# A change to a kernel

A Trainium2 kernel in raw Bass. Each change is traced through the code before it is run; then its result is given, and at the end why.

## The inputs

From the reference program:

~~~python
D_MODEL = 1024
BATCH = 1
SEQ = 256
DEPTH = 1
HEAD_DIM = 64
N_DIFF_HEADS = D_MODEL // HEAD_DIM // 2
DIFF_QK_DIM = HEAD_DIM // 2
N_DIL_HEADS = D_MODEL // HEAD_DIM // 2
N_HEADS_TOTAL = N_DIFF_HEADS + N_DIL_HEADS
MIX_WIDTH = N_HEADS_TOTAL * HEAD_DIM
DIL_PATTERNS = ((128, 1), (512, 4), (2048, 16))
Q_BLOCK = 128
N_EXPERTS = 32
TOP_K = 4
D_FF = D_MODEL
SWIGLU_LIMIT = 7.0
SWIGLU_ALPHA = 1.702
MOE_BLOCK = 256
NORM_EPS = 1e-5
DIFF_Q_COLS = N_DIFF_HEADS * 2 * DIFF_QK_DIM
DIFF_K_COLS = N_DIFF_HEADS * 2 * DIFF_QK_DIM
DIFF_V_COLS = N_DIFF_HEADS * HEAD_DIM
DIL_Q_COLS = N_DIL_HEADS * HEAD_DIM
DIL_K_COLS = N_DIL_HEADS * HEAD_DIM
DIL_V_COLS = N_DIL_HEADS * HEAD_DIM
IN_COLS = DIFF_Q_COLS + DIFF_K_COLS + DIFF_V_COLS + DIL_Q_COLS + DIL_K_COLS + DIL_V_COLS
kernel_name = "hybrid_diffattn_dilated_moe_block"
_drawn_inputs = setup_inputs
def setup_inputs(seed: int = 0) -> dict:
    key = jax.random.key(seed)
    ks = jax.random.split(key, 18)
    f32 = jnp.float32
    nrm = lambda k, shape, scale: jax.random.normal(k, shape, f32) * scale
    return {
        "x": nrm(ks[0], (BATCH, SEQ, D_MODEL), 1.0),
        "attn_norm_w": 1.0 + nrm(ks[1], (DEPTH, D_MODEL), 0.02),
        "w_in": nrm(ks[2], (DEPTH, D_MODEL, IN_COLS), D_MODEL ** -0.5),
        "diff_lambda_q1": nrm(ks[3], (DEPTH, DIFF_QK_DIM), 0.1),
        "diff_lambda_k1": nrm(ks[4], (DEPTH, DIFF_QK_DIM), 0.1),
        "diff_lambda_q2": nrm(ks[5], (DEPTH, DIFF_QK_DIM), 0.1),
        "diff_lambda_k2": nrm(ks[6], (DEPTH, DIFF_QK_DIM), 0.1),
        "diff_subln_w": 1.0 + nrm(ks[7], (DEPTH, HEAD_DIM), 0.02),
        "w_out": nrm(ks[8], (DEPTH, MIX_WIDTH, D_MODEL), MIX_WIDTH ** -0.5),
        "ffn_norm_w": 1.0 + nrm(ks[9], (DEPTH, D_MODEL), 0.02),
        "router_w": nrm(ks[10], (DEPTH, D_MODEL, N_EXPERTS), D_MODEL ** -0.5),
        "router_b": nrm(ks[11], (DEPTH, N_EXPERTS), 0.01),
        "w_gate_up": nrm(ks[12], (DEPTH, N_EXPERTS, D_MODEL, 2 * D_FF), D_MODEL ** -0.5),
        "b_gate_up": nrm(ks[13], (DEPTH, N_EXPERTS, 2 * D_FF), 0.01),
        "w_down": nrm(ks[14], (DEPTH, N_EXPERTS, D_FF, D_MODEL), D_FF ** -0.5),
        "b_down": nrm(ks[15], (DEPTH, N_EXPERTS, D_MODEL), 0.01),
        "final_norm_w": 1.0 + nrm(ks[16], (D_MODEL,), 0.02),
    }
def setup_inputs(seed=0):
    import zlib
    import numpy as np
    out = dict(_drawn_inputs(seed))
    spreads = {}
    factors = {'b_gate_up': 8.0, 'b_down': 8.0, 'final_norm_w': 2.858}
    for name, (base, spread) in spreads.items():
        noise = np.random.default_rng([zlib.crc32(name.encode()), seed]).standard_normal(out[name].shape)
        drawn = base * np.exp(spread * noise) if base else spread * noise
        out[name] = __import__('jax').numpy.asarray(drawn.astype(out[name].dtype))
    for name, factor in factors.items():
        out[name] = (out[name] * factor).astype(out[name].dtype)
    return out
~~~

## The kernel

This version passes the check below. Parts that the changes do not touch are left out, as marked.

~~~python
import numpy as np
import concourse.bass as bass
from concourse import mybir
from concourse.alu_op_type import AluOpType as ALU
from contextlib import ExitStack
F32 = mybir.dt.float32
I32 = mybir.dt.int32
U32 = mybir.dt.uint32
BF16 = mybir.dt.bfloat16
ACT = mybir.ActivationFunctionType
AX = mybir.AxisListType
P = 128
T, D = 256, 1024
TT = T // P
KT = D // P
HD = 64
NH = 8
DK = HD // 2
EPS = 1e-5
LAM_INIT = 0.8 - 0.6
NE, TOPK, FF = 32, 4, 1024
LIMIT, ALPHA = 7.0, 1.702
CAP = 64
PAIRS = NE // 2
ROUNDS = T // CAP
SLOPES = [2.0 ** (-8.0 * (i + 1) / (2 * NH)) for i in range(2 * NH)]
FAR = 1e30
# ... lines 28 to 33 stand in the diff
              w_gate_up, b_gate_up, w_down, b_down, final_norm_w, out):
    ctx = ExitStack()
    with ctx:
        def sb(name, shape, dt=F32):
            return ctx.enter_context(nc.sbuf_tensor(name, shape, dt))
        def sem(name):
            return ctx.enter_context(nc.semaphore(name))
        gu_ring = sb("gu_ring", [P, 2 * GUN, WS])
        dn_ring = sb("dn_ring", [P, 2 * DNN, WS])
        xres = sb("xres", [P, TT, D])
        mixed = sb("mixed", [P, 2 * WS + 2048 + 7424])
        hmix = mixed[:, 2 * WS:2 * WS + 2048].rearrange("p (a d) -> p a d", a=TT)
        shared = mixed[:, 2 * WS + 2048:2 * WS + 2048 + 7424]
        dn_odd = mixed[:, 0:4 * WS].rearrange("p (s c) -> p s c", s=4)
        dn_whole = [dn_ring[:, :, :], dn_odd]
        dn_slot = [dn_ring[:, 0:2, :], dn_ring[:, 2:4, :], dn_odd[:, 0:2, :], dn_odd[:, 2:4, :]]
        posm = sb("posm", [P, TT, 2 + NE * ROUNDS + 2])
        gates = sb("gates", [P, TT, NE + 1])
        ident = sb("ident", [P, P])
        iota = sb("iota", [P, CAP])
# ... lines 54 to 60 stand in the diff
        qkT = gu_ring[:, 13:15, :].rearrange("p s (m t) -> p (s m) t", t=T)
        vS = gu_ring[:, 15, :].rearrange("p (a c) -> p a c", a=TT)
        NB = 2 * FF + D
        dn_flat = dn_ring[:, :, :].rearrange("p s c -> p (s c)")
        bias_rows, bias_rest = dn_flat[:, 0:NB], dn_flat[:, 2 * WS:2 * WS + NB]
        def part(a, n):
            return shared[:, a:a + n]
        mixT = part(0, 2048).rearrange("p (k t) -> p k t", k=KT)
        x1T = [part(3584, 1024).rearrange("p (k t) -> p k t", k=KT)] * TT
        scores = [part(2048 + 768 * i, 768).rearrange("p (m j) -> p m j", m=2) for i in range(2)]
        probs = [part(3584 + 384 * i, 384) for i in range(2)]
        probsT = [part(4352, 384), part(2048 + 768 + 384, 384)]
        dist_diff = part(4736, 384)
        dist_dil = part(5120, 384)
        mult = part(5504, 384)
# ... lines 76 to 83 left out
        prm_rows = part(3584, P)[0:16, :]
        dist_int = part(4352, 384).bitcast(I32)
        mod_int = part(3584 + P, 384).bitcast(I32)
        sel_k = part(2048, 128).bitcast(BF16).rearrange("p (a k e) -> p a k e", a=TT, k=TOPK)
        selg_k = part(2304, 256).rearrange("p (a k e) -> p a k e", a=TT, k=TOPK)
        chosen = part(2560, TT * NE).rearrange("p (a e) -> p a e", a=TT)
        logits = part(2624, TT * NE).rearrange("p (a e) -> p a e", a=TT)
        slot0 = part(2688, TT * NE).rearrange("p (a e) -> p a e", a=TT)
        logitsT = part(3072, T)
        iota_1 = part(2848, CAP)
        iota_e = part(2752, NE)
        top_v = part(2784, 16).rearrange("p (a k) -> p a k", a=TT)
        top_i = part(2800, 16).bitcast(U32).rearrange("p (a k) -> p a k", a=TT)
        top_f = part(2816, 16).rearrange("p (a k) -> p a k", a=TT)
        top_e = part(2832, 16).rearrange("p (a k) -> p a k", a=TT)
# ... lines 99 to 104 stand in the diff
        selg = part(5504, 256).rearrange("p (a e n) -> p a e n", a=TT, e=2)
        bias_sel = [part(5760 + CAP // 2 * i, CAP // 2).bitcast(BF16) for i in range(2)]
        expert_of = part(5824, NE + 1)
        psum = ctx.enter_context(nc.psum_tensor("psum", [P, 8, 512], F32))
        bank = [psum[:, i, :] for i in range(8)]
        x_in = [sem(f"x_in{i}") for i in range(TT)]
        prm_in = sem("prm_in")
        small_in = sem("small_in")
        bias_in = sem("bias_in")
        rw_in = sem("rw_in")
        ffn_in = sem("ffn_in")
        w_in_first = [sem(f"w_in_first{i}") for i in range(2)]
# ... lines 117 to 123 stand in the diff
        dn_in = [sem(f"dn_in{i}") for i in range(4)]
        fw_in = sem("fw_in")
        gu_tail = [sem(f"gu_tail{i}") for i in range(6)]
        dn_tail = [sem(f"dn_tail{i}") for i in range(5)]
        gate_done = sem("gate_done")
        actT_rest = sem("actT_rest")
        actT_rest_done = sem("actT_rest_done")
        out_done = sem("out_done")
        pool_step = sem("pool_step")
        tables = sem("tables")
        tri_made = sem("tri_made")
        filler_made = sem("filler_made")
        dve_step = sem("dve_step")
        sq_done = sem("sq_done")
        weighted = sem("weighted")
# ... lines 139 to 199 left out
        gu_used = sem("gu_used")
        dn_used = sem("dn_used")
# ... lines 202 to 224 left out
        def _(sp):
            xv = x.rearrange(tok, p=P)
            for a in range(TT):
                sp.dma_start(xres[:, a, :], xv[:, a, :]).then_inc(x_in[a], 16)
            w_in_v = w_in.rearrange("o (k p) c -> p (o k) c", p=P)
            for k in range(2):
                sp.dma_start(gu_ring[:, 0, D * k:D * (k + 1)], w_in_v[:, k, 0:D]).then_inc(w_in_first[k], 16)
            for g in range(3):
                if g == 1:
                    for q in range(3):
                        rows = bias_rows[NE * q:NE * (q + 1), :]
                        sp.dma_start(rows[:, 0:2 * FF], b_gate_up[0, :, :]).then_inc(bias_in, 16)
                        sp.dma_start(rows[:, 2 * FF:NB], b_down[0, :, :]).then_inc(bias_in, 16)
                    for i, v in enumerate((lq1, lk1, lq2, lk2)):
                        sp.dma_start(lam_rows[:, i, :], v.broadcast_to([P, DK])).then_inc(small_in, 16)
                    sp.dma_start(rb[:, :], router_b.broadcast_to([P, NE])).then_inc(small_in, 16)
                for q in range(g == 0, 4):
                    s = 4 * g + q
                    sp.dma_start(gu_ring[:, s, :].rearrange("p (k c) -> p k c", k=2),
# ... lines 244 to 260 stand in the diff
                             dn_v[:, bass.ds(e, 1), q, :]).then_inc(dn_in[slot], 16)
            for s in range(GUN):
                if s == 2:
                    load_dn(1, 1, 0)
                    sp.wait_ge(bias_split, 1)
                    for q in range(4):
                        sp.dma_start(dn_ring[:, q, :].rearrange("p (k c) -> p k c", k=2),
                                     w_out_v[:, 2 * q:2 * q + 2, :]).then_inc(w_out_in[q], 16)
                if s < 6:
                    sp.wait_ge((dqk_used, eq_used, ev_used)[s // 2], 2 * (s % 2) + 2)
                elif s == 6:
                    sp.wait_ge(ev_used, 4)
                    sp.wait_ge(scores_done, NH)
                if s < 7:
                    load_gu(s // 4, s // 4, s % 4)
            sp.wait_ge(mixT_done, NH // 2)
            sp.dma_start(dn_odd[:, 2, :], dn_v[:, 1, 1, 0:WS]).then_inc(dn_in[3], 16)
            sp.wait_ge(scores_done, 2 * NH)
            sp.dma_start(gu_ring[:, 14, :], gu_v[:, 1, 3, 0:WS]).then_inc(gu_in[7], 16)
# ... lines 280 to 283 left out
            sp.dma_start(gu_ring[:, 15, :], gu_v[:, 1, 3, WS:2 * WS]).then_inc(gu_in[7], 16)
            sp.wait_ge(w_out_used, 9)
            sp.dma_start(dn_ring[:, 2, :], dn_v[:, 0, 1, 0:WS]).then_inc(dn_in[1], 16)
            sp.wait_ge(x1_done, 2 * TT)
            sp.dma_start(dn_ring[:, 3, :], dn_v[:, 0, 1, WS:2 * WS]).then_inc(dn_in[1], 16)
            sp.dma_start(dn_odd[:, 3, :], dn_v[:, 1, 1, WS:2 * WS]).then_inc(dn_in[3], 16)
            def gu(e, chunks=range(4)):
                for q in chunks:
                    sp.wait_ge(gu_used, GUN * (e // 2 - 1) + (4 * (e % 2) + q + 1) + EXTRA)
                    load_gu(e, e % 2, q)
            def dn(e):
                for q in range(DNN):
                    sp.wait_ge(dn_used, 2 * (e - 2) + q + 1)
                    load_dn(e, e % 2, q)
            def gu_part(e, k, value):
                sp.wait_ge(gu_used, value)
                sp.dma_start(gu_ring[:, k, :], gu_v[:, e, k // 2, WS * (k % 2):WS * (k % 2 + 1)]).then_inc(gu_in[k // 2], 16)
            sp.wait_ge(half_row_used, 1)
            sp.dma_start(gu_ring[:, 0, 0:FF], gu_v[:, 2, 0, 0:FF]).then_inc(gu_in[0], 16)
            sp.wait_ge(gu_used, 1)
            sp.dma_start(gu_ring[:, 0, FF:WS], gu_v[:, 2, 0, FF:WS]).then_inc(gu_in[0], 16)
            for k in range(1, 6):
                gu_part(2, k, k + 1)
            sp.wait_ge(gu_used, 7)
            load_gu(2, 0, 3)
            sp.wait_ge(rounds_ready, 1)
            more = sp.value_load(more_rounds[0:1, 0:1], min_val=0, max_val=ROUNDS - 1)
            gu(3)
            dn(2)
            dn(3)
            gu(4)
            dn(4)
            gu(5)
            dn(5)
# ... lines 318 to 324 stand in the diff
                    load_dn(e + half, half, q)
            def load_dn_wide(j, e, half):
# ... lines 327 to 338 stand in the diff
                    load_gu(e + half, half, q)
            j = more * PAIRS + (PAIRS - 2)
            for half in range(2):
                load_gu_late(j, NE - 4, half)
                load_dn_both(j, NE - 4, half)
            j = more * PAIRS + (PAIRS - 1)
# ... lines 345 to 351 stand in the diff
            sp.wait_ge(gu_used, j * GUN + EXTRA)
            for b in range(2):
                for q in range(2):
                    sp.dma_start(gu_ring[:, 14 + q, FF * b:FF * (b + 1)], last4[:, 2 + q, FF * b:FF * (b + 1)])\
                        .then_inc(gu_tail[2 + 2 * b + q], 16)
            sp.wait_ge(dn_used, j * (2 * DNN))
            sp.dma_start(dn_odd[:, 0, :], dn_v[:, NE - 1, 0, 0:WS]).then_inc(dn_tail[0], 16)
            sp.dma_start(dn_odd[:, 2, :], dn_v[:, NE - 1, 1, 0:WS]).then_inc(dn_tail[2], 16)
            sp.dma_start(dn_odd[:, 1, :], dn_v[:, NE - 1, 0, WS:2 * WS]).then_inc(dn_tail[1], 16)
            sp.dma_start(dn_odd[:, 3, 0:D], dn_v[:, NE - 1, 1, WS:WS + D]).then_inc(dn_tail[3], 16)
            sp.dma_start(dn_odd[:, 3, D:WS], dn_v[:, NE - 1, 1, WS + D:2 * WS]).then_inc(dn_tail[4], 16)
            sp.wait_ge(gu_used, j * GUN + EXTRA + 1)
            sp.dma_start(gu_ring[:, 0, 0:D], final_norm_w.rearrange("(a d) -> a d", a=1).broadcast_to([P, D]))\
                .then_inc(fw_in, 16)
# ... lines 366 to 419 left out
        def _(act):
            act.dma_start(prm_rows[0:8, :], attn_norm_w.rearrange("o (k p) -> (o k) p", p=P)).then_inc(prm_in, 16)
            act.dma_start(prm_rows[8:16, :], ffn_norm_w.rearrange("o (k p) -> (o k) p", p=P)).then_inc(prm_in, 16)
            def squares(a):
                return nc.scalar.activation(hmix[:, a, :], xres[:, a, :], ACT.Square, accum_out=st[:, a:a + 1])
            def x1_squares(a):
                b = (6, 2)[a]
                return nc.scalar.activation(psum[:, b:b + 2, :], xres[:, a, :].rearrange("p (c n) -> p c n", c=2), ACT.Square,
# ... lines 428 to 431 left out
            for b, turned in ((0, KT + 2), (2, KT + 6)):
# ... lines 433 to 438 left out
                for k in (2 * b, 2 * b + 1):
                    nc.scalar.activation(hT[:, k, :], bank[4 + b][:, T * (k % 2):T * (k % 2 + 1)], ACT.Copy,
                                         scale=prm[:, k:k + 1]).then_inc(hT_ready_a, 1)
            act.wait_ge(lam_sum, 1)
            nc.scalar.activation(st[:, 6:8], st[:, 4:6], ACT.Exp).then_inc(lam_exp, 1)
            for i in range(2):
                act.dma_start(prm[HD * i:HD * (i + 1), 16:17], subln_w.rearrange("o d -> d o")).then_inc(sub_in, 16)
            def keep_v(done, n, b0, c0):
                act.wait_ge(done, n)
                act.wait_ge(rs_ready, 1)
                for a in range(TT):
                    last = nc.scalar.activation(vS[:, a, c0:c0 + 512], bank[b0 + a][:, :], ACT.Copy,
# ... lines 451 to 463 left out
            def turn_probs(g):
# ... lines 465 to 467 left out
                elif g >= 1:
                    act.wait_ge(pv_done, min(g, NH))
                nc.scalar.activation(probsT[g % 2 if g >= NH else 0], bank[6][:, 0:384], ACT.Copy).then_inc(probsT_ready, 1)
            def keep_pv(g):
                act.wait_ge(pv_done, g + 1)
                nc.scalar.activation(hmix[:, :, HD * g:HD * (g + 1)],
                                     bank[7][:, 0:P].rearrange("p (a d) -> p a d", a=TT), ACT.Copy).then_inc(pv_read, 1)
            def keep_mixT(kt):
# ... lines 476 to 478 left out
                scale = prm[:, 16:17] if kt < NH // 2 else 1.0
                nc.scalar.activation(mixT[:, kt, :], bank[7][:, P:P + T], ACT.Copy, scale=scale)\
                    .then_inc(mixT_ready, 1)
            exps(0)
            for g in range(2 * NH + 1):
# ... lines 484 to 497 left out
                if g == NH:
                    act.wait_ge(scores_read, NH)
                    act.dma_start(rw, router_w.rearrange("o (k p) e -> p (o k) e", p=P)).then_inc(rw_in, 16)
                    act.dma_start(ffn_p[:, :].rearrange("p (q j) -> p q j", j=2),
                                  ffn_norm_w.rearrange("o (q p j) -> p (o q) j", p=P, j=2)).then_inc(ffn_in, 16)
            keep_mixT(NH - 1)
            for a in range(TT):
                if a == 1:
                    act.wait_ge(x1T_done, KT + 4)
                    nc.scalar.activation(x1T[1][:, 0:4, :].rearrange("p k t -> p (k t)"), bank[6][:, :], ACT.Copy)\
# ... lines 508 to 510 left out
                if a == 0:
                    act.wait_ge(x1T_done, 4)
                    nc.scalar.activation(x1T[0][:, 0:4, :].rearrange("p k t -> p (k t)"), bank[4][:, :], ACT.Copy)\
# ... lines 514 to 518 left out
            more = act.value_load(more_rounds[0:1, 0:1], min_val=0, max_val=ROUNDS - 1)
            act.wait_ge(consts, 2)
            nc.scalar.activation(st[:, 61:62], st[:, 61:62], ACT.Sigmoid, scale=ALPHA).then_inc(sig_top, 1)
            def keep_actT(n, width=512):
                act.wait_ge(actT_done, n)
                nc.scalar.activation(actT[:, 0:width], bank[7][:, 0:width], ACT.Copy).then_inc(actT_ready, 1)
            def keep_y(n):
                act.wait_ge(dn_used, n)
                nc.scalar.activation(yrow, bank[4][:, :], ACT.Copy).then_inc(yrow_ready, 1)
            def keep_comb(n, b=7):
                act.wait_ge(selT_done, n)
                nc.scalar.activation(combT, bank[b][:, 0:T], ACT.Copy).then_inc(combT_ready, 1)
            def expert(j, half, last=False):
                def nth(m, c):
                    return j * (2 * m) + (m * half + c)
                if last:
                    act.wait_ge(gate_done, 1)
                else:
                    act.wait_ge(gu_used, nth(4, 4) + EXTRA)
                nc.scalar.activation(sig_t, bank[2][:, :], ACT.Sigmoid, scale=ALPHA).then_inc(sig_ready, 1)
                keep_actT(nth(1, 1), 256 if last else 512)
                if last:
                    keep_comb(nth(1, 1), 2)
                    keep_y(nth(DNN, DNN))
                else:
                    keep_y(nth(DNN, DNN))
                    keep_comb(nth(1, 1))
# ... lines 546 to 553 stand in the diff
            keep_y(DNN)
            keep_comb(1)
            keep_actT(2)
# ... lines 557 to 567 stand in the diff
            expert(more * PAIRS + (PAIRS - 1), 0)
            expert(more * PAIRS + (PAIRS - 1), 1, last=True)
            for a in range(TT):
                act.wait_ge(acc_done, a + 1)
                b = (0, 5)[a]
                nc.scalar.activation(dn_odd[:, 3, D * a:D * (a + 1)].rearrange("p (c n) -> p c n", c=2), psum[:, b:b + 2, :],
                                     ACT.Square, accum_out=st[:, a:a + 1]).then_inc(sq_done, 1)
            out_v = out.rearrange(tok, p=P)
            for a in range(TT):
                c = 1 - a
                act.wait_ge(weighted, a + 1)
                act.wait_ge(rs_ready, 4 + NH // 2 + a)
                piece = hmix[:, a, 512 * c:512 * (c + 1)]
                nc.scalar.activation(piece, piece, ACT.Copy, scale=st[:, 2 + a:3 + a]).then_inc(piece_done_a, 1)
                act.wait_ge(piece_done_a, a + 1)
                act.dma_start(out_v[:, a, 512 * c:512 * (c + 1)], piece).then_inc(out_done, 16)
        @block.tensor
        def _(pe):
# ... lines 586 to 592 left out
            def turn_x(a, k):
                c = T * (k % 2) + P * a
                turn(bank[4 + k // 2][:, c:c + P], xres[:, a, P * k:P * (k + 1)]).then_inc(hT_done, 1)
            def project(chunk, k):
                s = 4 * chunk + k // 2
                base = D * (k % 2)
                w = gu_ring[:, s, base:base + D]
                if s == 0:
                    pe.wait_ge(w_in_first[k], 16)
                elif k % 2 == 0:
# ... lines 603 to 616 left out
            def project_half(chunk, h, k):
                g = (1, 2, 2)[chunk]
                w = gu_ring[:, 4 * g + k // 2, D * (k % 2):D * (k % 2) + D]
# ... lines 620 to 623 left out
                if chunk == EV:
                    last = mm(bank[h][:, :], hT[:, k, P * h:P * (h + 1)], w[:, 512:D], start=(k == 0), stop=(k == KT - 1))
# ... lines 626 to 633 left out
                elif k == KT - 1:
# ... lines 635 to 643 left out
            for k in range(KT):
# ... lines 645 to 655 left out
                elif k % 2 == 0:
# ... lines 657 to 720 left out
            def out_half(kt, a, c):
# ... lines 722 to 727 left out
                w0 = D * (kt % 2) + 512 * c
# ... lines 729 to 742 left out
            for g in range(2 * NH):
# ... lines 744 to 752 left out
                elif g % 2 and g + 1 < 2 * NH:
# ... lines 754 to 764 left out
                elif g >= NH + 2 and g % 2 == 0:
                    pv_pair(g - 2)
            def turn_x1(a, k):
# ... lines 768 to 772 left out
                turn(bank[b][:, c:c + P], xres[:, a, P * k:P * (k + 1)]).then_inc(x1T_done, 1)
            def router_logits(a):
                b, p0 = LOGITS[a]
                for k in range(KT):
# ... lines 777 to 779 left out
                    elif k == 4:
                        pe.wait_ge(x1T_ready_v, a + 1)
                    elif k == 6 and a == 1:
# ... lines 783 to 791 left out
            def begin_sum(a, c):
                return mm(bank[(0, 5)[a] + c][:, :], ident[:, :], xres[:, a, 512 * c:512 * (c + 1)], start=True,
# ... lines 794 to 814 left out
            def first_gather(k, a):
                b, c = k // 2 % 2, 2 * P * (k // 4) + P * (k % 2)
                rows = xres[:, a, :].rearrange("t (q p j) -> t q j p", p=P, j=2)[:, k // 2, k % 2, :]
# ... lines 818 to 839 left out
            def gather(v, turned=True):
                pe.wait_ge(sel_ready, v)
                for k in range(KT):
                    b, c = 2 + k // 4, P * (k % 4)
                    for a in range(TT):
                        rows = xres[:, a, P * k:P * (k + 1)]
                        if not turned:
                            rows = xres[:, a, :].rearrange("t (q p j) -> t q j p", p=P, j=2)[:, k // 2, k % 2, :]
# ... lines 848 to 870 left out
            def gate_up_bias(v, half, gathered=None, b0=2):
                pe.wait_ge(bias_sel_ready, v)
                for b in range(2):
                    if gathered is not None:
                        pe.wait_ge(xg_ready, gathered * 2 + (b + 1))
                    for c in range(2):
                        mm(bank[b0 + b][CAP * c:CAP * (c + 1), :], bias_sel[half][0:3 * NE, :],
                           group(bias3[0:3 * NE, FF * b:FF * (b + 1)], c), start=True, stop=False, skip_group_check=True)
            def times_gate_up(k, b, half, b0):
                w = gu_ring[:, 8 * half + k, FF * b:FF * (b + 1)]
                for c in range(2):
                    last = mm(bank[b0 + b][CAP * c:CAP * (c + 1), :], xg[:, k, CAP * half:CAP * (half + 1)],
# ... lines 883 to 885 left out
            def first_gate_up(ks):
                for k in ks:
# ... lines 888 to 894 left out
                    if k != 6:
                        last.then_inc(gu_used, 1)
# ... lines 897 to 902 left out
            def last_gate_up(v):
                for k in range(6):
                    if k >= 4:
                        pe.wait_ge(gu_tail[k - 4], 16)
                    elif k % 2 == 0:
                        pe.wait_ge(gu_in[4 + k // 2], 16 * (FIRST + 2))
                    for b in range(2):
                        last = times_gate_up(k, b, 1, 2)
                    if k % 2:
                        last.then_inc(gu_used, 1)
                pe.wait_ge(yrow_ready, v)
                down_bias(1)
                for b in range(2):
                    for k in (6, 7):
# ... lines 917 to 931 stand in the diff
                        last = times_gate_up(k, b, half, b0)
                    if k % 2:
                        last.then_inc(gu_used, 1)
            def down_wide(j, half):
                pe.wait_ge(dn_wide[half], j * 16 - 16 * (FIRST - 1))
                for k in range(KT):
                    a0 = P * (k % 4) + CAP * (k // 4)
                    for c in range(2):
                        w0 = D * (k % 2) + 512 * c
                        last = mm(bank[4][CAP * c:CAP * (c + 1), :], actT[:, a0:a0 + CAP],
                                  dn_whole[half][:, k // 2, w0:w0 + 512], start=False, stop=(k == KT - 1),
                                  skip_group_check=True)
                    if k % 4 == 3:
                        last.then_inc(dn_used, 1)
            def nth_down(n, half):
                return [(2 * half + q, 16 * (n + (q == 1))) for q in range(DNN)]
            def down(j, half, loaded, tail=False):
                for k in (0, 1, 4, 5, 2, 3, 6, 7) if tail else range(KT):
# ... lines 950 to 956 left out
                    elif k % 4 == 0:
                        pe.wait_ge(dn_in[slot], value)
                    a0 = P * (k % 4) + CAP * (k // 4)
                    for c in range(2):
                        w0 = D * (k % 2) + 512 * c
# ... lines 962 to 964 left out
                    if k == KT - 1 or k == 3:
                        last.then_inc(dn_used, 1)
# ... lines 967 to 974 left out
            def expert(j, half, loaded, last_one=False, turned=True):
                def nth(m, c):
                    return j * (2 * m) + (m * half + c)
                list(combine(nth(1, 0)))
                if not last_one:
                    down_bias(half)
                turn_act(nth(1, 1), 3 if last_one else 7)
                if half == 0:
                    gate_up_bias(nth(1, 2), 1)
                elif last_one:
                    turn_sel(nth(1, 1), 2)
                else:
                    gather(j + 2, turned)
                pe.wait_ge(actT_ready, nth(1, 1))
                if last_one:
                    down(j, half, loaded, tail=True)
                    return
                if loaded is None:
                    down_wide(j, half)
                else:
                    down(j, half, loaded)
                turn_sel(nth(1, 1))
                if half == 1:
                    gate_up_bias(nth(1, 2), 0, j + 2)
# ... lines 999 to 1009 left out
                    last.then_inc(gather_done, 1)
            first_gate_up(range(4, KT))
            pe.wait_ge(rounds_ready, 1)
            gate_up_bias(2, 1, b0=5)
            gate_up(0, 1, ks=range(4), b0=5, wide=False)
            turn_act(1)
            gate_up(0, 1, ks=range(4, KT), b0=5, wide=False)
            down_bias(0)
            pe.wait_ge(actT_ready, 1)
            down(0, 0, nth_down(1, 0))
            turn_sel(1)
            pe.wait_ge(act_ready, 2)
            for a in range(TT):
                for c in range(2):
# ... lines 1024 to 1045 stand in the diff
            expert(j, 0, nth_down(FIRST + 1, 0))
            gate_up(j, 1, late=1)
            expert(j, 1, nth_down(FIRST + 1, 1))
            gate_up(j + 1, 0, late=2)
            j = more * PAIRS + (PAIRS - 1)
            expert(j, 0, nth_down(FIRST + 2, 0))
            last_gate_up(more * (2 * PAIRS) + 2 * PAIRS - 1)
            expert(j, 1, nth_down(FIRST + 2, 1), last_one=True)
            for last in combine(more * (2 * PAIRS) + 2 * PAIRS):
                last.then_inc(acc_done, 1)
        @block.vector
        def _(dve):
            V = nc.vector
            count = [0]
            def link(ins):
# ... lines 1061 to 1067 left out
            def mean_square(rs_count, sums, value):
                dve.wait_ge(sums, value)
                V.tensor_scalar(st[:, 0:2], st[:, 0:2], 1.0 / D, EPS, ALU.mult, ALU.add).then_inc(ms_ready, 1)
                dve.wait_ge(rs_ready, rs_count)
            dve.wait_ge(prmT_done, 1)
            V.tensor_copy(prm[:, 0:16], bank[0][:, 0:16]).then_inc(prm_ready, 1)
            dve.wait_ge(prm_ready, 1)
            for b, turned in ((1, KT + 4), (3, KT + 8)):
                dve.wait_ge(hT_done, turned)
                V.tensor_tensor(hT[:, 2 * b:2 * b + 2, :], bank[4 + b][:, :].rearrange("p (k t) -> p k t", k=2),
                                prm[:, 2 * b:2 * b + 2].unsqueeze(2).broadcast_to([P, 2, T]), ALU.mult)\
# ... lines 1079 to 1177 left out
            for g in range(2 * NH):
# ... lines 1179 to 1190 left out
                if g == 2:
                    dve.wait_ge(sub_in, 16 * 2)
                    V.tensor_scalar(prm[:, 16:17], prm[:, 16:17], 1.0 - LAM_INIT, None, ALU.mult).then_inc(sub_ready, 1)
# ... lines 1194 to 1203 left out
            V.tensor_tensor(rw, rw, prm[:, 8:16].unsqueeze(2).broadcast_to([P, KT, NE]), ALU.mult).then_inc(rw_ready, 1)
# ... lines 1205 to 1209 left out
            def choose_bias(e, half):
                V.tensor_copy(bias_sel[half][0:3 * NE, :],
                              expert_of[0:3 * NE, bass.ds(e, 1)].broadcast_to([3 * NE, CAP])).then_inc(bias_sel_ready, 1)
            choose_bias(0, 0)
            def add_x1(a):
                for c in range(2):
                    dve.wait_ge(x1_done, 2 * a + c + 1)
                    xs = xres[:, a, 512 * c:512 * (c + 1)]
# ... lines 1218 to 1222 left out
            def mean_of(a):
                dve.wait_ge(sq_done, 2 + a)
                V.tensor_scalar(st[:, a:a + 1], st[:, a:a + 1], 1.0 / D, EPS, ALU.mult, ALU.add).then_inc(ms_ready, 1)
# ... lines 1226 to 1229 left out
            wide = [P, TOPK, NE]
            def choose_experts(a):
# ... lines 1232 to 1241 left out
                V.tensor_tensor(sel_k[:, a, :, :], iota_e.unsqueeze(1).broadcast_to(wide),
                                top_f[:, a, 0:TOPK].unsqueeze(2).broadcast_to(wide), ALU.is_equal)\
# ... lines 1244 to 1278 left out
            dve.wait_ge(ffn_in, 16)
            dve.wait_ge(top_exp, 2)
            link(V.reciprocal(st[:, 52:54], st[:, 48:50]))
            link(V.tensor_tensor(top_e[:, :, 0:TOPK], top_e[:, :, 0:TOPK],
                                 st[:, 52:54].unsqueeze(2).broadcast_to([P, TT, TOPK]), ALU.mult))
            link(V.tensor_tensor(selg_k, sel_k, top_e[:, :, 0:TOPK].unsqueeze(3).broadcast_to(wide2), ALU.mult))
            first_xg(0)
            first_xg(1)
            link(V.tensor_reduce(gates[:, :, 0:NE], selg_k.rearrange("p a k e -> p a e k"), AX.X, ALU.add))
            link(V.tensor_copy(gates[:, :, NE:NE + 1], gates[:, :, 0:1]))
            four = [P, TT, 2, CAP]
            def one_hot(dst, c, n):
                return V.tensor_tensor(dst, posm[:, :, bass.ds(c, n)].unsqueeze(3).broadcast_to(four),
                                       iota[:, :].unsqueeze(1).unsqueeze(1).broadcast_to(four), ALU.is_equal)
            def choose(pos_c, gate_c, chain):
# ... lines 1294 to 1300 stand in the diff
                                    w[:, 4 * b:4 * b + 4].unsqueeze(2).broadcast_to([P, 4, P]), ALU.mult)\
                        .then_inc(xg_ready, 1)
            for r in range(ROUNDS):
                link(V.tensor_scalar(posm[:, :, 2 + NE * r:2 + NE * (r + 1)], slot0, 1.0 + CAP * r, None, ALU.subtract))
            for i in range(2, 4):
                first_xg(i)
            dve.wait_ge(counts_done, 1)
            link(V.reduce_max(st[:, 54:55], bank[5][:, 0:NE], AX.X))
            link(V.tensor_scalar(st[:, 55:56], st[:, 54:55], float(CAP), 1.0, ALU.is_gt, ALU.add))
            for r in range(2, ROUNDS):
                link(V.scalar_tensor_tensor(out=st[:, 55:56], in0=st[:, 54:55], scalar=float(CAP * r), in1=st[:, 55:56],
                                            op0=ALU.is_gt, op1=ALU.add))
            V.tensor_scalar(more_rounds[:, :], st[:, 55:56], 1.0, None, ALU.subtract).then_inc(rounds_ready, 1)
            choose(2, 0, link)
# ... lines 1315 to 1317 left out
            more = dve.value_load(more_rounds[0:1, 0:1], min_val=0, max_val=ROUNDS - 1)
# ... lines 1319 to 1325 left out
            def activate(n, chain, b0=2, sig=sig_t):
                chain(V.tensor_scalar(up_t, bank[b0 + 1][:, :], 1.0 - LIMIT, 1.0 + LIMIT, ALU.max, ALU.min))
                dve.wait_ge(sig_ready, n)
                chain(V.scalar_tensor_tensor(out=up_t, in0=bank[b0][:, :], scalar=LIMIT, in1=up_t, op0=ALU.min,
# ... lines 1330 to 1332 left out
            def expert(j, half, chain, last=False, last_pair=False):
                def nth(m, c):
                    return j * (2 * m) + (m * half + c)
                i = j % PAIRS
                if not last:
                    dve.wait_ge(bias_used, nth(1, 0))
                    choose_bias(i * 2 + (half + 1), 1 - half)
                if half == 0 and not last_pair:
                    next_sel(j, chain)
                if last:
                    dve.wait_ge(sig_ready, nth(1, 1))
                    chain(V.scalar_tensor_tensor(out=sig_t, in0=bank[2][:, :], scalar=LIMIT, in1=sig_t, op0=ALU.min,
                                                 op1=ALU.mult))
                    dve.wait_ge(gu_used, nth(4, 4) + EXTRA)
                    chain(V.tensor_scalar(up_t, bank[3][:, :], 1.0 - LIMIT, 1.0 + LIMIT, ALU.max, ALU.min))
                    V.scalar_tensor_tensor(out=act_t, in0=sig_t, scalar=st[:, 59:60], in1=up_t, op0=ALU.min,
                                           op1=ALU.mult).then_inc(act_ready, 1)
                    dve.wait_ge(actT_rest_done, 1)
                    V.tensor_copy(actT[:, 256:512], bank[3][:, 256:512]).then_inc(actT_rest, 1)
                    return
                dve.wait_ge(gu_used, nth(4, 4) + EXTRA)
                activate(nth(1, 1), chain)
                if half == 1:
                    keep_xg(j + 2)
                dve.wait_ge(selT_done, nth(1, 1))
                choose(j * 2 + (half + 3), i * 2 + (half + 1), chain)
            def pair(j, last_pair=False):
# ... lines 1360 to 1362 left out
                    ins.then_inc(dve_loop, 1)
                    dve.wait_ge(dve_loop, (j - 1) * STEPS + at[0])
                expert(j, 0, chain, last_pair=last_pair)
                expert(j, 1, chain, last=last_pair, last_pair=last_pair)
            choose_bias(1, 1)
            next_sel(0, link)
            dve.wait_ge(gu_used, 4 + EXTRA)
            activate(1, link)
            dve.wait_ge(gu_used, 8 + EXTRA)
            activate(2, link, 5, yrow)
            dve.wait_ge(selT_done, 1)
            choose(3, 1, link)
            dve.wait_ge(bias_used, 1)
            choose_bias(2, 0)
# ... lines 1377 to 1386 stand in the diff
            pair(more * PAIRS + (PAIRS - 1), True)
            final_w = gu_ring[:, 0, 0:D]
            dve.wait_ge(fw_in, 16)
            for a in range(TT):
                c = 1 - a
                dve.wait_ge(sq_done, 4 + a)
                V.tensor_scalar(st[:, a:a + 1], st[:, a:a + 1], 1.0 / D, EPS, ALU.mult, ALU.add).then_inc(ms_ready, 1)
                V.tensor_tensor(hmix[:, a, 512 * c:512 * (c + 1)], bank[(0, 5)[a] + c][:, :],
                                final_w[:, 512 * c:512 * (c + 1)], ALU.mult).then_inc(weighted, 1)
                dve.wait_ge(rs_ready, 4 + NH // 2 + a)
                V.scalar_tensor_tensor(out=hmix[:, a, 512 * a:512 * (a + 1)], in0=bank[(0, 5)[a] + a][:, :],
                                       scalar=st[:, 2 + a:3 + a], in1=final_w[:, 512 * a:512 * (a + 1)],
                                       op0=ALU.mult, op1=ALU.mult).then_inc(piece_done, 1)
_INS = ['x', 'attn_norm_w', 'w_in', 'diff_lambda_q1', 'diff_lambda_k1', 'diff_lambda_q2', 'diff_lambda_k2',
        'diff_subln_w', 'w_out', 'ffn_norm_w', 'router_w', 'router_b', 'w_gate_up', 'b_gate_up', 'w_down', 'b_down',
        'final_norm_w']
def kernel(**inputs):
# ... lines 1404 to 1411 left out
    out = nc.dram_tensor("out_0_dram", (1, T, D), F32, kind="ExternalOutput").ap()
# ... lines 1413 to 1415 left out
~~~

## The check

Each version is built for the chip and then run in the instruction-level simulator with its race detector on. The run must end, and the outputs must be finite and agree with the reference within bounds. A version can fail by a data race, a semaphore race, a deadlock, NaN or inf, wrong values, a read of memory that it has not written, or a refusal by the build. The simulator fills memory that was never written with NaN and refuses most reads of bytes that still belong to an earlier tile. The race detector takes semaphore waits and drains, with what follows from them, as order. Queue order serves between TensorE's matmuls and transposes, except in the row-tile case below; on another engine it does not order a compute instruction's write after an earlier compute instruction's read, whatever the distance. It also counts as data races, when nothing orders them, two engines on one PSUM bank and 32-partition quadrant, reads included; two matmuls from different row tiles of one tiling mode into one bank and quadrant; and two Pool instructions in which different Q7 cores both read or both write the same 16 partitions, the cores being counted from each operand's start partition. A wait on an engine's compute instruction covers its earlier compute instructions. Most reads of SBUF or PSUM bytes last written under another tensor's name are refused, padding included.

## Change 1, to the kernel above

~~~diff
--- before.py
+++ after.py
@@ -28,6 +28,7 @@
 WS = 2048
 GUN, DNN = 8, 2
 FIRST = 3
+PARTS = 11
 SCRATCH = 256
 EXTRA = 3
 def moe_block(nc, x, attn_norm_w, w_in, lq1, lk1, lq2, lk2, subln_w, w_out, ffn_norm_w, router_w, router_b,
@@ -54,7 +55,7 @@
         prm = sb("prm", [P, 17])
         rb = sb("rb", [P, NE])
         ffn_p = sb("ffn_p", [P, KT])
-        ffn_4 = prm[:, 0:KT]
+        ffn_8 = prm[:, 0:KT]
         st = sb("st", [P, 64])
         more_rounds = sb("more_rounds", [P, 1], I32)
         hT = gu_ring[:, 12, :].rearrange("p (k t) -> p k t", k=KT)
@@ -99,6 +100,7 @@
         xg = part(3584, 1024).rearrange("p (k n) -> p k n", k=KT)
         up_t = act_t = part(2560, 512)
         sig_t = actT = part(2048, 512)
+        x1_stage = part(2048, D)
         combT = part(3328, 256)
         yrow = part(4608, 512)
         sel = part(5248, 256).rearrange("p (a e n) -> p a e n", a=TT, e=2)
@@ -117,7 +119,8 @@
         w_in_in = [sem(f"w_in_in{i}") for i in range(12)]
         w_out_in = [sem(f"w_out_in{i}") for i in range(4)]
         gu_in = [sem(f"gu_in{i}") for i in range(GUN)]
-        gu_wide = [sem(f"gu_wide{i}") for i in range(4)]
+        gu_whole = [sem(f"gu_whole{i}") for i in range(2)]
+        gu_part_in = [sem(f"gu_part_in{i}") for i in range(4)]
         dn_wide = [sem(f"dn_wide{i}") for i in range(2)]
         x1_copied = sem("x1_copied")
         x1_turned = sem("x1_turned")
@@ -244,17 +247,20 @@
                                  w_in_v[:, 2 * q:2 * q + 2, D * g:D * (g + 1)]).then_inc(w_in_in[s], 16)
             w_out_v = w_out.rearrange("o (k p) c -> p (o k) c", p=P)
             gu_v = w_gate_up[0, :, :, :].rearrange("e (q p j) c -> p e q (j c)", p=P, j=2)
-            gu_v4 = w_gate_up[0, :, :, :].rearrange("e (q p j) c -> p e q (j c)", p=P, j=4)
+            gu_v8 = w_gate_up[0, :, :, :].rearrange("e (p j) c -> p e (j c)", p=P)
             dn_v = w_down[0, :, :, :].rearrange("e (p q k) c -> p e q (k c)", p=P, k=4)
             dn_v8 = w_down[0, :, :, :].rearrange("e (p k) c -> p e (k c)", p=P)
             def load_gu(e, half, q):
                 s = 4 * half + q
-                w = gu_v[:, e, q, :] if e < 4 else gu_v4[:, e, q // 2, 2 * WS * (q % 2):2 * WS * (q % 2 + 1)]
+                w = gu_v[:, e, q, :] if e < 4 else gu_v8[:, e, 2 * WS * q:2 * WS * (q + 1)]
                 sp.dma_start(gu_ring[:, 2 * s:2 * s + 2, :].rearrange("p j c -> p (j c)"), w).then_inc(gu_in[s], 16)
-            def load_wide(e, half, q):
+            def load_whole(e, half):
+                sp.dma_start(gu_ring[:, GUN * half:GUN * (half + 1), :].rearrange("p (e j) c -> p e (j c)", e=1),
+                             gu_v8[:, bass.ds(e, 1), :]).then_inc(gu_whole[half], 16)
+            def load_part(e, half, q):
                 r = GUN * half + 4 * q
-                sp.dma_start(gu_ring[:, r:r + 4, :].rearrange("p (e j) c -> p e (j c)", e=1),
-                             gu_v4[:, bass.ds(e, 1), q, :]).then_inc(gu_wide[2 * half + q], 16)
+                sp.dma_start(gu_ring[:, r:r + 4, :].rearrange("p j c -> p (j c)"),
+                             gu_v8[:, e, 4 * WS * q:4 * WS * (q + 1)]).then_inc(gu_part_in[2 * half + q], 16)
             def load_dn(e, half, q):
                 slot = 2 * half + q
                 sp.dma_start(dn_slot[slot].rearrange("p (e j) c -> p e (j c)", e=1),
@@ -318,7 +324,10 @@
             def load_gu_half(j, e, half):
                 for q in range(2):
                     sp.wait_ge(gu_used, j * GUN + (4 * half + 2 * q + 2 - GUN + EXTRA))
-                    load_wide(e + half, half, q)
+                    load_part(e + half, half, q)
+            def load_gu_whole(j, e, half):
+                sp.wait_ge(gu_used, j * GUN + (4 * half + 4 - GUN + EXTRA))
+                load_whole(e + half, half)
             def load_dn_both(j, e, half):
                 for q in range(DNN):
                     sp.wait_ge(dn_used, j * (2 * DNN) + (DNN * half + q + 1 - 2 * DNN))
@@ -327,12 +336,19 @@
                 sp.wait_ge(dn_used, j * (2 * DNN) + (DNN * half - DNN))
                 sp.dma_start(dn_whole[half].rearrange("p (e s) c -> p e (s c)", e=1),
                              dn_v8[:, bass.ds(e + half, 1), :]).then_inc(dn_wide[half], 16)
-            with sp.Fori(0, more * PAIRS + (PAIRS - FIRST - 2)) as i:
-                j = i + FIRST
+            for half in range(2):
+                load_gu_half(FIRST, 2 * FIRST, half)
+                load_dn_wide(FIRST, 2 * FIRST, half)
+            with sp.Fori(0, more * PAIRS + (PARTS - FIRST - 1)) as i:
+                j = i + (FIRST + 1)
                 e = (j % PAIRS) * 2
                 for half in range(2):
-                    load_gu_half(j, e, half)
+                    load_gu_whole(j, e, half)
                     load_dn_wide(j, e, half)
+            for n in range(PARTS, PAIRS - 2):
+                for half in range(2):
+                    load_gu_half(more * PAIRS + n, 2 * n, half)
+                    load_dn_wide(more * PAIRS + n, 2 * n, half)
             def load_gu_late(j, e, half, chunks=range(4)):
                 for q in chunks:
                     sp.wait_ge(gu_used, j * GUN + (4 * half + q + 1 - GUN + EXTRA))
@@ -345,7 +361,7 @@
             load_gu_late(j, NE - 2, 0)
             load_dn_both(j, NE - 2, 0)
             load_gu_late(j, NE - 2, 1, range(2))
-            last4 = gu_v4[:, NE - 1, 1, :].rearrange("p (j c) -> p j c", j=4)
+            last4 = gu_v8[:, NE - 1, 4 * WS:8 * WS].rearrange("p (j c) -> p j c", j=4)
             sp.wait_ge(gu_used, j * GUN - 1 + EXTRA)
             sp.dma_start(gu_ring[:, 12, :], last4[:, 0, :]).then_inc(gu_tail[0], 16)
             sp.dma_start(gu_ring[:, 13, :], last4[:, 1, :]).then_inc(gu_tail[1], 16)
@@ -546,8 +562,8 @@
             act.wait_ge(gu_used, 4 + EXTRA)
             nc.scalar.activation(sig_t, bank[2][:, :], ACT.Sigmoid, scale=ALPHA).then_inc(sig_ready, 1)
             keep_actT(1)
-            act.dma_start(ffn_4.rearrange("p (q j) -> p q j", j=4),
-                          ffn_norm_w.rearrange("o (q p j) -> p (o q) j", p=P, j=4)).then_inc(ffn_in, 16)
+            act.dma_start(ffn_8.rearrange("p (o j) -> p o j", o=1),
+                          ffn_norm_w.rearrange("o (p j) -> p o j", p=P)).then_inc(ffn_in, 16)
             act.wait_ge(gu_used, 8 + EXTRA)
             nc.scalar.activation(yrow, bank[5][:, :], ACT.Sigmoid, scale=ALPHA).then_inc(sig_ready, 1)
             act.wait_ge(act_ready, 2)
@@ -557,11 +573,12 @@
             keep_y(2 * DNN)
             keep_comb(2)
             act.wait_ge(combT_ready, 2)
-            for i in range(2 * TT):
-                if i:
-                    act.wait_ge(x1_turned, i)
-                nc.scalar.activation(bank[7][:, :], xres[:, i // 2, 512 * (i % 2):512 * (i % 2 + 1)], ACT.Copy)\
-                    .then_inc(x1_copied, 1)
+            act.wait_ge(dn_used, 2 * DNN)
+            for a in range(TT):
+                if a:
+                    act.wait_ge(x1_turned, a)
+                nc.scalar.activation(x1_stage, xres[:, a, :], ACT.Copy).then_inc(x1_copied, 1)
+            act.wait_ge(x1_turned, TT)
             with act.Fori(0, more * PAIRS + (PAIRS - 2)) as i:
                 expert(i + 1, 0)
                 expert(i + 1, 1)
@@ -917,15 +934,18 @@
                         pe.wait_ge(gu_tail[2 + 2 * b + k - 6], 16)
                         last = times_gate_up(k, b, 1, 2)
                     last.then_inc((gate_done, gu_used)[b], 1)
-            def gate_up(j, half, ks=range(KT), b0=2, wide=True, late=0):
+            def gate_up(j, half, ks=range(KT), b0=2, wide=True, late=0, part=0):
                 for k in ks:
                     s = 4 * half + k // 2
                     if late and k % 2 == 0:
                         pe.wait_ge(gu_in[s], 16 * (FIRST + late) + parts_more(s))
                     elif late:
                         pass
-                    elif wide and k % 4 == 0:
-                        pe.wait_ge(gu_wide[2 * half + k // 4], j * 16 - 16 * (FIRST - 1))
+                    elif part:
+                        if k % 4 == 0:
+                            pe.wait_ge(gu_part_in[2 * half + k // 4], 16 * part)
+                    elif wide and k == 0:
+                        pe.wait_ge(gu_whole[half], j * 16 - 16 * FIRST)
                     elif not wide and k % 2 == 0:
                         pe.wait_ge(gu_in[s], j * 16 + 16 + parts_more(s))
                     for b in range(2):
@@ -1024,22 +1044,32 @@
                     begin_sum(a, c)
             expert(0, 1, nth_down(1, 1), turned=False)
             gate_up(1, 0, wide=False)
-            pe.wait_ge(x1_turned, 2 * TT)
+            pe.wait_ge(x1_turned, TT)
             for j in range(1, FIRST):
                 expert(j, 0, nth_down(j + 1, 0))
                 gate_up(j, 1, wide=False)
                 expert(j, 1, nth_down(j + 1, 1))
-                gate_up(j + 1, 0, wide=(j + 1 == FIRST))
+                gate_up(j + 1, 0, wide=False, part=int(j + 1 == FIRST))
+            expert(FIRST, 0, None)
+            gate_up(FIRST, 1, part=1)
+            expert(FIRST, 1, None)
+            gate_up(FIRST + 1, 0)
             more = pe.value_load(more_rounds[0:1, 0:1], min_val=0, max_val=ROUNDS - 1)
-            with pe.Fori(0, more * PAIRS + (PAIRS - FIRST - 3)) as i:
-                j = i + FIRST
+            with pe.Fori(0, more * PAIRS + (PARTS - FIRST - 2)) as i:
+                j = i + (FIRST + 1)
                 expert(j, 0, None)
                 gate_up(j, 1)
                 expert(j, 1, None)
                 gate_up(j + 1, 0)
+            for n in range(PARTS - 1, PAIRS - 3):
+                j = more * PAIRS + n
+                expert(j, 0, None)
+                gate_up(j, 1, part=(n - PARTS + 2 if n >= PARTS else 0))
+                expert(j, 1, None)
+                gate_up(j + 1, 0, part=n - PARTS + 3)
             j = more * PAIRS + (PAIRS - 3)
             expert(j, 0, None)
-            gate_up(j, 1)
+            gate_up(j, 1, part=PAIRS - 3 - PARTS + 2)
             expert(j, 1, None)
             gate_up(j + 1, 0, late=1)
             j = more * PAIRS + (PAIRS - 2)
@@ -1294,7 +1324,7 @@
                 chain(one_hot(selg, pos_c, 1))
                 V.tensor_tensor(selg, selg, gates[:, :, bass.ds(gate_c, 1)].unsqueeze(3).broadcast_to(four),
                                 ALU.mult).then_inc(selg_ready, 1)
-            def keep_xg(v, w=ffn_4):
+            def keep_xg(v, w=ffn_8):
                 for b in range(2):
                     dve.wait_ge(gather_done, v * 2 + (b + 1))
                     V.tensor_tensor(xg[:, 4 * b:4 * b + 4, :], bank[2 + b][:, :].rearrange("p (k n) -> p k n", k=4),
@@ -1377,10 +1407,11 @@
             keep_xg(2, ffn_p)
             dve.wait_ge(selT_done, 2)
             choose(4, 2, link)
-            for i in range(2 * TT):
-                dve.wait_ge(x1_copied, i + 1)
-                V.tensor_copy(xres[:, i // 2, 512 * (i % 2):512 * (i % 2 + 1)].rearrange("t (j p) -> t j p", j=4),
-                              bank[7][:, :].rearrange("t (p j) -> t j p", j=4)).then_inc(x1_turned, 1)
+            for a in range(TT):
+                dve.wait_ge(x1_copied, a + 1)
+                V.tensor_copy(xres[:, a, :].rearrange("t (j p) -> t j p", j=KT),
+                              x1_stage.rearrange("t (p j) -> t j p", j=KT)).then_inc(x1_turned, 1)
+            dve.wait_ge(x1_turned, TT)
             dve.wait_ge(ffn_in, 16 * 2)
             with dve.Fori(0, more * PAIRS + (PAIRS - 2)) as i:
                 pair(i + 1)
~~~

### Trace

1. Hunks in order.
- `PARTS = 11`; `ffn_8` replaces `ffn_4` over `prm[:, 0:8]`; `x1_stage = part(2048, D)` is new.
- Semaphores: four `gu_wide` give way to two `gu_whole` and four `gu_part_in`.
- SP: `gu_v8` replaces `gu_v4`; `load_whole` and `load_part` are new; pair 3 and pairs 11 to 13 are peeled; `last4` is re-sliced.
- ACT: `ffn_8` is loaded by DMA; x1 is copied to SBUF in 2 pieces instead of to bank 7 in 4.
- PE: `gate_up` gains `part`; the loops are peeled; the `x1_turned` wait becomes 2.
- DVE: `keep_xg` defaults to `ffn_8`; there are 2 turning copies and an added wait.

2. Index agreement. `gu_v8` gives partition p, slice j the row d = 8p+j. `load_gu` with q writes `gu_ring` slots 8·half+2q and +1 from columns `2*WS*q`, so j = 2q, 2q+1. `load_part` with q=1 writes slots 8·half+4..7 from `4*WS`, so j = 4..7. `load_whole` writes all eight. `times_gate_up` reads `8 * half + k`, so slot k holds d = 8p+k. The turning copy puts old column 8p+j at column 128j+p, and `gather` reads `P * k:P * (k + 1)`, which gives d = 8p+k. `ffn_8[p, j]` is ffn_norm[8p+j], and `keep_xg` multiplies k by column k. All three agree.

3. Do experts with the old layout meet turned rows? Experts 0 to 3 use `gu_v` in pairs 0 and 1. `expert(0, 1, ..., turned=False)` gathers version 2, for pair 1, with `ffn_p`. PE then waits `x1_turned` 2 before `expert(1, 0)`, and `expert(1, 1)` gathers version 3, for pair 2 (experts 4 and 5), which come through `gu_v8`. In extra rounds `load_whole` brings experts 0 to 3 through `gu_v8` as well, against turned rows. No mixture arises.

4. Tail slices. `last4` is j = 4..7 of expert 31. Slots 12 and 13 take its 0 and 1, and slots 14+q take `2 + q`. `load_gu_late(..., range(2))` fills slots 8 to 11 with j = 0..3. Consistent.

5. SP trip counts. Pair 3 is peeled. The loop runs 16·more+7 trips, j = 4..16·more+10. The peeled tail is `range(11, 14)`: 11, 12, 13. Pairs 14 and 15 stay with the late loads. Every pair is loaded once.

6. PE side. j=2 ends with `gate_up(3, 0, part=1)`. Then come `gate_up(3, 1, part=1)` and `gate_up(4, 0)`. The loop runs 16·more+6 trips, j = 4..16·more+9, ending with gate_up(10, 0). For n=10: `gate_up(10,1)` with part 0 is wide; `gate_up(11,0)` has part 2. For n=11: parts 2 and 3. For n=12: 3 and 4. For pair 13, half 1: 16-3-11+2 = 4. Pair 14 is late=1. The pair sequence matches SP.

7. Semaphore values. `gu_part_in` receives 16 for pair 3, then 32, 48, 64 for pairs 11, 12, 13, equal to parts 1 to 4. `gu_whole` for pair j has 16(j-3), and the wait is 16j-48: 16 at j=4, 64 at j=7, 112 at j=10 with more=0. `dn_wide` counts from pair 3 without a gap: 16(j-2), against the wait 16j-32. The late `gu_in` waits are unaffected, since pairs 3 to 13 do not increment `gu_in`.

8. Can a ring slot be overwritten early? `gu_used` reaches 8j+4·half+q+1+3 after a chunk. `load_gu_half(3, ...)` waits 21, 23, 25, 27: the chunks of pair 2. `load_gu_whole` for j=4 waits 31 and 35, the end of pair 3's halves (24+4+3 and 24+8+3). For j=11 the parts wait 85, 87, 89, 91, pair 10's chunk pairs plus 16·8·more. The next DMA on each of `gu_whole`, `gu_part_in` and `dn_wide` is issued only after PE has consumed the previous one, so two in flight never share one of these, the hazard the Trainium skill's DMA page describes.

9. Could the single wait at k==0 leave later slots unguarded? The one DMA covers all eight slots and its full 16 means that all data landed. PE's later k follow that wait. Guarded.

10. Does peeling create a cycle? SP needs gate_up(j-1,0), down(j-1,0), gate_up(j-1,1), down(j-1,1) for its four loads of pair j, at 8j-1, 4j-2, 8j+3, 4j. PE meets them in that order and needs pair j only afterwards. Progress holds.

11. DMA shape. A whole load has 128 rows of 16384 fp32, exactly 64 KiB. The skill's descriptor hazard concerns rows longer than 64 KiB with no usable divisor; 16384 divides freely. The SBUF side is slots 0..7 or 8..15 contiguous, within 16 slots.

12. What lies under `x1_stage`? It is shared 2048..3071, or mixed 8192..9215. `dn_odd` ends at mixed 8192, so weight DMAs miss it. It exactly covers `sig_t`/`actT` and `up_t`/`act_t`. `combT` starts at 3328, `xg` at 3584. Older tables there (`slot0`, `iota_e`) are already overwritten by `activate(1)`.

13. Is ACT's first write to the stage ordered? DVE's write of act_t: `act.wait_ge(act_ready, 2)`. PE's read of act_t: `keep_actT(2)` waits `actT_done` 2. PE's reads of actT: `dn_used` 4. DVE's earlier read of sig_t precedes act_ready 2. ACT's own actT write precedes PE's down, hence `dn_used` 4.

14. Second trip and leaving it. ACT waits `x1_turned` 1 before rewriting the stage. DVE waits `x1_copied` 1, then 2. After trip two DVE reads the stage; its later up_t write sits behind `dve.wait_ge(x1_turned, TT)`; queue order alone does not serve there. ACT's next sig_t write sits behind its own wait for 2.

15. Is DVE's write to `xres` ordered after all readers? ACT's read is covered by `x1_copied`. PE's `begin_sum` and gather(2) precede the down whose `dn_used` 4 ACT saw, and `keep_xg(2)` waited the gather. PE's next reads follow `x1_turned` 2. The two rows are disjoint. `begin_sum` keeps natural order for the result.

16. `ffn_8`: DMA shapes are [P, 1, 8] on both sides; DVE waits `ffn_in` 32 before the loop. The columns of `prm` are those that `ffn_4` occupied. Bank 7 only loses a use. Semaphores grow by two; their total cannot be formed from the printed lines.

17. Forecast: no fault follows from the printed lines. The riskiest new access is ACT's write of `x1_stage` over `actT` and `act_t`, closed by `act.wait_ge(dn_used, 2 * DNN)` with `actT_done` 2; its reuse is closed by the `x1_turned` waits. A small doubt remains about the 64 KiB rows and the omitted lines.

Verdict before the run: it passes the check (chance of passing: 87 in 100).

### Result

The version passed the check.

## Why change 1 passed

A near version failed with a data race:

~~~text
RaceCondition: Single-core race (core 0)
READ(gu_ring) without proper synchronization with prior op WRITE(gu_ring) that updates gu_whole1 to 112, but this READ only waited on gu_whole1 >= 96. The prior op is SDMA packets on HWDGE queue of SP (qSPDynamicHW) engines 0,1,2,3,4,5,6,7,8,9,10,11,12,13,14,15 (#105 on engine 0).
[cut]
~~~

From that version to this one:

~~~diff
--- before.py
+++ after.py
@@ -1065,5 +1065,5 @@
                 j = more * PAIRS + n
                 expert(j, 0, None)
-                gate_up(j, 1, part=max(0, n - PARTS + 2))
+                gate_up(j, 1, part=(n - PARTS + 2 if n >= PARTS else 0))
                 expert(j, 1, None)
                 gate_up(j + 1, 0, part=n - PARTS + 3)
~~~

The easiest place to break is where single-DMA loading meets two-part loading. SP loads pair 10 whole, in the last trip of its `Fori` (j reaches `more * PAIRS + 10`), and loads pairs 11 to 13 in parts. PE peels one pair earlier: `range(PARTS - 1, PAIRS - 3)` gives n = 10, 11, 12. At n = 10, the second half of pair 10 is therefore read outside PE's loop but was loaded by `load_whole`.

`part=(n - PARTS + 2 if n >= PARTS else 0)` gives 0 there, so `gate_up` takes the `wide` branch and waits `gu_whole[1]` for 16·10 − 48 = 112.

The near version's `max(0, n - PARTS + 2)` gives 1 at n = 10. PE then waits `gu_part_in[2]` and `gu_part_in[3]` for 16, values already reached by pair 3. Its last wait on `gu_whole[1]` was pair 9's, 96. The message names exactly this: the write takes `gu_whole1` to 112 and the read waited only for 96.

The rule comes from the code and the message: a read must be ordered after the DMA that filled its slots, here by a wait for the count posted by that DMA. The Trainium skill's DMA page adds that only the full increment means the data has landed. A stale read on a chip is possible; not run.

The trace in hindsight. The forecast was right. Step 6 decided it: for n = 10 it gives `gate_up(10,1)` part 0, the wide wait, and step 7 puts that wait at 112, the very value in the near version's message. Recounted: part values 2, 2, 3, 3, 4, 4 after it, `gu_part_in` 16 to 64, SP trips 16·more+7 against PE's 16·more+6, and `gu_used` waits 21 to 27, 31, 35 and 85 to 91 all agree with the code. The pass settles, for the build and simulator, the doubts of step 17 about 64 KiB rows and omitted lines, and the unformed semaphore total of step 16. It does not settle how the chip handles those rows.

To carry over. When a loader switches between two semaphores at some iteration and the consumer's loop is peeled one iteration apart, evaluate the consumer's selector at the boundary iteration for each half, and check that it names the semaphore and count of the DMA that filled those slots. A wait on the other semaphore may already be satisfied by an earlier load.
